# A change to a kernel

A Trainium2 kernel in Tile for eight cores. Each change is traced through the code before it is run; then its result is given, and at the end why.

## The inputs

From the reference program:

~~~python
D_MODEL = 1024
BATCH = 1
SEQ = 1024
DEPTH = 1
N_META = 16
CHUNK = 128
HGRN_HEADS = 4
HGRN_HEAD_DIM = 128
HGRN_WIDTH = HGRN_HEADS * HGRN_HEAD_DIM
CONV_GROUPS = 4
CONV_WIDTH_CH = 512
CONV_K = 3
MIX_WIDTH = HGRN_WIDTH + CONV_WIDTH_CH
IN_PROJ_WIDTH = 4 * HGRN_WIDTH + 3 * CONV_WIDTH_CH
N_EXPERTS = 64
TOP_K = 8
EXPERT_FF = 256
SHARED_FF = 256
ROUTED_SCALE = 2.5
EXPERT_BLOCK = 128
EPS = 1e-6
kernel_name = 'hymba_hgrn2_shortconv_moe'
_drawn_inputs = setup_float32
def setup_float32(seed: int = 0) -> dict:
    key = jax.random.key(0)
    ks = jax.random.split(key, 20)
    nrm = jax.random.normal
    return {
        'x': nrm(ks[0], (BATCH, SEQ, D_MODEL), jnp.float32),
        'meta_tokens': nrm(ks[1], (N_META, D_MODEL), jnp.float32),
        'norm_mix_g': 1.0 + 0.02 * nrm(ks[2], (DEPTH, D_MODEL), jnp.float32),
        'w_in': nrm(ks[3], (DEPTH, D_MODEL, IN_PROJ_WIDTH), jnp.float32) * D_MODEL ** -0.5,
        'lb_table': 0.5 * nrm(ks[4], (DEPTH + 1, HGRN_WIDTH), jnp.float32),
        'hgrn_norm_g': 1.0 + 0.02 * nrm(ks[5], (DEPTH, HGRN_WIDTH), jnp.float32),
        'conv_w': nrm(ks[6], (DEPTH, CONV_K, CONV_WIDTH_CH), jnp.float32) * CONV_K ** -0.5,
        'conv_norm_g': 1.0 + 0.02 * nrm(ks[7], (DEPTH, CONV_WIDTH_CH), jnp.float32),
        'w_out': nrm(ks[8], (DEPTH, MIX_WIDTH, D_MODEL), jnp.float32) * MIX_WIDTH ** -0.5,
        'norm_ffn_g': 1.0 + 0.02 * nrm(ks[9], (DEPTH, D_MODEL), jnp.float32),
        'w_router': nrm(ks[10], (DEPTH, D_MODEL, N_EXPERTS), jnp.float32) * D_MODEL ** -0.5,
        'router_bias': 0.01 * nrm(ks[11], (DEPTH, N_EXPERTS), jnp.float32),
        'w_gate_e': nrm(ks[12], (DEPTH, N_EXPERTS, D_MODEL, EXPERT_FF), jnp.float32) * D_MODEL ** -0.5,
        'w_up_e': nrm(ks[13], (DEPTH, N_EXPERTS, D_MODEL, EXPERT_FF), jnp.float32) * D_MODEL ** -0.5,
        'w_down_e': nrm(ks[14], (DEPTH, N_EXPERTS, EXPERT_FF, D_MODEL), jnp.float32) * EXPERT_FF ** -0.5,
        'w_gate_s': nrm(ks[15], (DEPTH, D_MODEL, SHARED_FF), jnp.float32) * D_MODEL ** -0.5,
        'w_up_s': nrm(ks[16], (DEPTH, D_MODEL, SHARED_FF), jnp.float32) * D_MODEL ** -0.5,
        'w_down_s': nrm(ks[17], (DEPTH, SHARED_FF, D_MODEL), jnp.float32) * SHARED_FF ** -0.5,
        'norm_final_g': 1.0 + 0.02 * nrm(ks[18], (D_MODEL,), jnp.float32),
    }
def setup_float32(seed=0):
    import zlib
    import numpy as np
    out = dict(_drawn_inputs(seed))
    spreads = {}
    factors = {}
    for name, (base, spread) in spreads.items():
        noise = np.random.default_rng([zlib.crc32(name.encode()), seed]).standard_normal(out[name].shape)
        drawn = base * np.exp(spread * noise) if base else spread * noise
        out[name] = __import__('jax').numpy.asarray(drawn.astype(out[name].dtype))
    for name, factor in factors.items():
        out[name] = (out[name] * factor).astype(out[name].dtype)
    return out
def setup_inputs():
    return {k: jnp.asarray(v).astype(jnp.bfloat16) for k, v in setup_float32(0).items()}
~~~

## The kernel

This version passes the check below. Parts that the changes do not touch are left out, as marked.

~~~python
import numpy as np
import concourse.bass as bass
from concourse import mybir
from concourse.kernels.custom_comms.mesh import (
    tile_mesh_allgather_device,
    tile_mesh_alltoall_device,
    tile_mesh_reducescatter_device,
)
F32 = mybir.dt.float32
F16 = mybir.dt.float16
BF16 = mybir.dt.bfloat16
U8 = mybir.dt.uint8
# ... lines 13 to 17 left out
PSUM = bass.MemoryType.PSUM
GROUPS = [list(range(8))]
# ... lines 20 to 22 left out
H = 16
NT = 512
T = H + NT
TOK = 1024
CAP = 192
NCH = CAP // 16
# ... lines 29 to 71 left out
def kernel(tc, ins, outs):
# ... lines 73 to 79 left out
    mask_d = nc.inline_tensor(m16, name="c_m16")
# ... lines 81 to 97 left out
    def after(ins, *deps):
        for d in deps:
            tc.add_manual_dep(
                ins.ins,
                d.ins.name,
                mybir.DependencyInfo(mybir.DependencyClass.Sync, mybir.DependencyReason.DATA),
                reason="pacing",
            )
        return ins
    with ExitStack() as st:
        P = st.enter_context(tc.tile_pool(name="const", bufs=1))
        W = st.enter_context(tc.tile_pool(name="wts", bufs=1))
        MX = ExitStack()
        M = MX.enter_context(tc.tile_pool(name="mix", bufs=1))
        MS = MX.enter_context(tc.tile_pool(name="mixs", bufs=2))
        xt = []
        for i in range(4):
            t = M.tile([128, 1024], BF16, name=f"xt{i}")
            nc.sync.dma_start(out=t[:], in_=x[bass.ds(s_half * 512 + i * 128, 128), :])
            xt.append(t)
        ident = P.tile([128, 128], F16, name="ident")
        nc.scalar.dma_start(out=ident[:], in_=ident_d[:, :])
        xh_m = M.tile([16, 1024], BF16, name="xh_m")
        xh_x = M.tile([16, 1024], BF16, name="xh_x")
        nc.scalar.dma_start(out=xh_m[:], in_=ins["meta_tokens"][:, :])
        nc.scalar.dma_start(out=xh_x[:], in_=x[496:512, :])
        halfm = P.tile([128, 1], F32, name="halfm")
        nc.sync.dma_start(out=halfm[:], in_=half_d[bass.ds(sp, 1)].rearrange("o p c -> (o p) c"))
# ... lines 126 to 135 stand in the diff
            nc.sync.dma_start(
                out=win[:, :, g, :],
# ... lines 138 to 144 stand in the diff
        nc.sync.dma_start(out=wout[:], in_=ins["w_out"][0].rearrange("(k p) n -> p k n", p=128))
        wr = W.tile([128, 8, 64], BF16, name="wr")
        nc.sync.dma_start(out=wr[:], in_=ins["w_router"][0].rearrange("(k p) n -> p k n", p=128))
        gffn = P.tile([128, 1024], BF16, name="gffn")
        nc.sync.dma_start(out=gffn[:], in_=ins["norm_ffn_g"][0:1, :].to_broadcast([128, 1024]))
        rbias = P.tile([128, 64], BF16, name="rbias")
        nc.sync.dma_start(out=rbias[:], in_=ins["router_bias"][0:1, :].to_broadcast([128, 64]))
        k16 = P.tile([128, c16.shape[1]], F16, name="k16")
        nc.sync.dma_start(out=k16[:], in_=c16_d[:, :])
# ... lines 154 to 168 stand in the diff
            b = pool.tile([128, 8, 256], BF16, name=f"wue{e}")
            c = pool.tile([128, 2, 1024], BF16, name=f"wde{e}")
            for t, n in ((a, "w_gate_e"), (b, "w_up_e"), (c, "w_down_e")):
                d = nc.sync.dma_start(out=t[:], in_=ins[n][0, e].rearrange("(k p) n -> p k n", p=128))
                after(d, *deps)
            wge.append(a)
            wue.append(b)
            wde.append(c)
# ... lines 177 to 182 left out
        one1 = P.tile([128, 1], F32, name="one1")
        nc.gpsimd.memset(one1[:], 1.0)
        epst = P.tile([128, 1], F32, name="epst")
        nc.gpsimd.memset(epst[:], EPS)
        z16 = P.tile([128, 512], F16, name="z16")
        nc.gpsimd.memset(z16[:], 0.0)
        h1 = P.tile([128, 1024], F32, name="h1")
        xT2 = P.tile([128, 8, 128], F16, name="xT2")
        xrow = P.tile([128, 1024], F16, name="xrow")
        gates = P.tile([128, 64], F16, name="gates")
        vT = P.tile([128, 32], F32, name="vT")
        def rstd_of(ss, n, dst):
            nc.scalar.activation(dst, ss, ACT.Ln, scale=1.0 / n, bias=epst[0 : dst.shape[0], :])
# ... lines 196 to 213 stand in the diff
                nc.vector.tensor_scalar_add(lb[:, 0:1], lb[:, 0:1], 1.0)
                nc.vector.reciprocal(lb[:, 0:1], lb[:, 0:1])
                nc.vector.tensor_scalar(lb[:, 1:2], lb[:, 0:1], -1.0, 1.0, op0=ALU.mult, op1=ALU.add)
# ... lines 217 to 249 stand in the diff
                        for k in range(8):
                            nc.tensor.matmul(
                                p_[:, j, 0 : a1 - a0],
                                lhsT=win[:, k, g, :],
                                rhs=xT[:, k, a0:a1],
                                start=(k == 0),
                                stop=(k == 7),
                            )
                    return p_
                def halves(t, p_, fn):
                    for j, (a0, a1) in enumerate(SPL):
                        fn(t[:, a0:a1], p_[:, j, 0 : a1 - a0])
                ez = M.tile([128, T], F32, name="ez")
                halves(ez, proj(1), lambda o, i_: nc.scalar.activation(o, i_, ACT.Exp, scale=-1.0))
                nc.scalar.activation(ez[:], ez[:], ACT.Ln, bias=one1[:])
                nc.scalar.activation(ez[:], ez[:], ACT.Exp, scale=-1.0)
                lf = M.tile([128, T], F32, name="lf")
                nc.scalar.activation(lf[:], ez[:], ACT.Ln, scale=omlb, bias=lbf)
                kk = M.tile([128, T], F32, name="kk")
                nc.vector.tensor_scalar(kk[:], ez[:], nomlb, omlb, op0=ALU.mult, op1=ALU.add)
                nc.vector.tensor_scalar_mul(kk[:, 0:H], kk[:, 0:H], hm1[:])
                b = M.tile([128, T], F32, name="b")
                nc.vector.tensor_tensor_scan(
                    b[:], one1[:, 0:1].to_broadcast([128, T]), lf[:], 0.0, op0=ALU.mult, op1=ALU.add
                )
                bx = b[:, H:T]
                kx = kk[:, H:T]
                b0 = b[:, H - 1 : H + 384 : 128]
                bend = b[:, H + 127 : T : 128]
                q = M.tile([128, T], F32, name="q")
                halves(q, proj(0), lambda o, i_: nc.scalar.copy(o, i_))
                qx = q[:, H:T]
                pvt = ps.tile([128, 4, 128], F32, name="b5")
                for i in range(4):
                    for k in range(8):
                        nc.tensor.matmul(
                            pvt[:, i, :],
                            lhsT=xT[:, k, H + i * 128 : H + (i + 1) * 128],
                            rhs=win[:, k, 2, :],
# ... lines 289 to 303 stand in the diff
                    bend.unsqueeze(2).to_broadcast([128, 4, 128]),
                    bx.rearrange("p (c t) -> p c t", c=4),
                    op=ALU.subtract,
                )
                nc.vector.tensor_tensor(
# ... lines 309 to 326 stand in the diff
                pdS = ps.tile([128, 4, 128], F32, name="b5")
                pdh = ps.tile([128, 128], F32, name="b7")
# ... lines 329 to 334 stand in the diff
                for c in range(4):
                    nc.vector.scalar_tensor_tensor(
                        S16[:] if c == 3 else S[:, c + 1, :],
                        S[:, c, :],
                        dcc[:, 0, c : c + 1],
                        pdS[:, c, :],
                        op0=ALU.mult,
                        op1=ALU.add,
# ... lines 343 to 371 stand in the diff
                            pA[s0 : s0 + L, c, s0 + L : s0 + 2 * L],
                            lhsT=kt_[:, n, :],
                            rhs=qt_[:, n, :],
# ... lines 375 to 389 stand in the diff
                    )
# ... lines 391 to 448 stand in the diff
                )
                Sall = M.tile([128, 4, 128], F16, name="Sall")
                for c in range(4):
# ... lines 452 to 477 stand in the diff
                sq = M.tile([128, 1024], BF16, name="sq2")
                for j in range(2):
                    for a in (1, 0):
                        for h in range(4):
# ... lines 482 to 488 left out
                for j in range(2):
                    js = slice(j * 512, (j + 1) * 512)
                    nc.vector.tensor_tensor(h1[:, js], po[:, j, :], xown[:, js], op=ALU.add)
                    nc.scalar.activation(sq[:, js], h1[:, js], ACT.Square, accum_out=ss2[:, j : j + 1])
                ss = MS.tile([128, 1], F32, name="ssx")
                nc.vector.tensor_add(ss[:], ss2[:, 0:1], ss2[:, 1:2])
                rs = MS.tile([128, 1], F32, name="rsx")
                rstd_of(ss[:], 1024, rs[:])
                pt = psD.tile([128, 8, 128], F16, name="pt")
                for j in range(2):
                    js = slice(j * 512, (j + 1) * 512)
                    nc.vector.scalar_tensor_tensor(
                        xrow[:, js], h1[:, js], rs[:], gffn[:, js], op0=ALU.mult, op1=ALU.mult
                    )
                    for k in range(j * 4, j * 4 + 4):
                        nc.tensor.transpose(pt[:, k, :], xrow[:, k * 128 : (k + 1) * 128], ident[:])
                    nc.vector.tensor_copy(xT2[:, j * 4 : j * 4 + 4, :], pt[:, j * 4 : j * 4 + 4, :])
                tile_mesh_allgather_device(
                    tc, rows_d[:, :], xrow[:], "R p f -> S (R p) f", replica_groups=GROUPS
# ... lines 508 to 512 left out
                nc.scalar.activation(sc[:], pl[:], ACT.Exp, scale=-1.0)
# ... lines 514 to 528 left out
                nc.vector.tensor_scalar(gates[:], mk[:], gsum[:], 2.5, op0=ALU.mult, op1=ALU.mult)
        with tc.tile_pool(name="moe", bufs=1) as Q, tc.tile_pool(name="moes", bufs=2) as QS:
            gR = Q.tile([128, 8, 8], F16, name="gR")
            tile_mesh_alltoall_device(
                tc, gR[:], gates[:].rearrange("p (s e) -> p s e", s=8), replica_groups=GROUPS
            )
            tc.keep_in_program_order(nc.scalar.preload_act_table_set("silu_and_others"))
            rowi = Q.tile([128, 2, 8], U32, name="rowi")
            rowg = Q.tile([128, 2, 8], U32, name="rowg")
            RW = Q.tile([128, 2, 2, 8], F32, name="RW")
            with tc.tile_pool(name="psI", bufs=1, space=PSUM) as psI:
                ps = psI.tile([128, 4, 128], F32, name="pgu0")
                for j in range(4):
                    w = wgs if j < 2 else wus
                    for k in range(8):
                        nc.tensor.matmul(
                            ps[:, j, :],
# ... lines 546 to 550 left out
                sl = Q.tile([128, 2, 128], F32, name="sl")
                nc.scalar.activation(sl[:], ps[:, 0:2, :], ACT.Silu)
                hs = Q.tile([128, 2, 128], BF16, name="hs")
                nc.vector.tensor_tensor(hs[:], sl[:], ps[:, 2:4, :], op=ALU.mult)
                pd = psI.tile([128, 2, 512], F32, name="pds")
                for j in range(2):
                    for f in range(2):
                        nc.tensor.matmul(
                            pd[:, j, :],
                            lhsT=hs[:, f, :],
                            rhs=wds[:, f, j * 512 : (j + 1) * 512],
                            start=(f == 0),
                            stop=(f == 1),
                        )
# ... lines 565 to 572 stand in the diff
                    after(
                        nc.scalar.dma_start(
                            out=part_d[lo:hi, :].rearrange("(r p) c -> p r c", p=128),
                            in_=zt[:].unsqueeze(1).to_broadcast([128, 4, 1024]),
                        ),
                        g_ms,
                    )
                after(nc.scalar.dma_start(out=part_d[TOK : TOK + 128, :], in_=zt[:]), g_ms)
                after(nc.scalar.dma_start(out=part_d[TOK + 128 : TOK + CAP, :], in_=zt[0 : CAP - 128, :]), g_ms)
                pp = psI.tile([128, 8, 8], F32, name="pp")
                nc.tensor.matmul(pp[:], lhsT=C16("tri"), rhs=Ms[:], start=True, stop=False)
                for tt in range(7):
                    nc.tensor.matmul(
                        pp[:, tt + 1 : 8, :],
                        lhsT=C16("ones"),
                        rhs=Ms[:, tt : tt + 1, :].to_broadcast([128, 7 - tt, 8]),
# ... lines 589 to 591 left out
                pos = Q.tile([128, 64], I32, name="pos")
                nc.vector.scalar_tensor_tensor(
# ... lines 594 to 597 left out
                    op0=ALU.mult,
                    op1=ALU.add,
                )
                jp = Q.tile([128, 64], I32, name="jp")
                nc.vector.tensor_scalar(jp[:], pos[:], 15, None, op0=ALU.bitwise_and)
                jc = Q.tile([128, 64], I32, name="jc")
                nc.vector.tensor_scalar(jc[:], pos[:], 4, None, op0=ALU.arith_shift_right)
                A = Q.tile([128, 64, 16], F16, name="A")
# ... lines 606 to 620 left out
                nc.vector.tensor_tensor(
                    B[:, :, 0, :, :],
                    B0v,
                    C16("tok8").unsqueeze(2).unsqueeze(3).to_broadcast([128, 8, 8, NCH]),
                    op=ALU.mult,
                )
                nc.vector.tensor_tensor(
                    B[:, :, 1, :, :], B0v, gR[:].unsqueeze(3).to_broadcast([128, 8, 8, NCH]), op=ALU.mult
                )
                pD = psI.tile([128, 2, 8, NCH], F32, name="pDi")
                for tt in range(8):
                    nc.tensor.matmul(
                        pD[:],
# ... lines 634 to 638 left out
                Dm = Q.tile([128, 2, 8, NCH], F16, name="Dm")
                nc.vector.tensor_tensor(
                    Dm[:],
                    pD[:],
                    C16("emask").unsqueeze(1).unsqueeze(3).to_broadcast([128, 2, 8, NCH]),
                    op=ALU.mult,
# ... lines 645 to 647 left out
                LM = Q.tile([128, 2, 8, NCH], F32, name="LM")
                nc.vector.tensor_tensor(
                    LM[:],
                    pL[:],
                    C32("cmask").unsqueeze(1).unsqueeze(2).to_broadcast([128, 2, 8, NCH]),
                    op=ALU.mult,
                )
                for b_, (c0, c1) in enumerate(((0, 8), (8, NCH))):
# ... lines 656 to 662 stand in the diff
                    RW[:, 0],
                    0.0,
                    C32("dump").unsqueeze(2).to_broadcast([128, 2, 8]),
                    op0=ALU.is_equal,
                    op1=ALU.mult,
                )
                nc.vector.tensor_tensor(rowi[:], t3[:], t2[:], op=ALU.add)
            with tc.tile_pool(name="psE", bufs=1, space=PSUM) as psE:
# ... lines 671 to 674 left out
                xrt = [
                    [Q.tile([128, 1024], F16, name=f"xr{b_}_{i}") for b_ in range(2)] for i in range(3)
                ]
                hbuf = [Q.tile([128, 2, 256], BF16, name=f"h_{i}") for i in range(2)]
                for i in range(2):
                    nc.gpsimd.memset(hbuf[i][:, :, CAP:256], 0.0)
                def gather(e):
                    xr[e] = []
                    for b_, (r0, n) in enumerate(BLK):
                        g = xrt[e % 3][b_]
                        nc.gpsimd.indirect_dma_start(
# ... lines 686 to 688 left out
                            in_offset=bass.IndirectOffsetOnAxis(ap=rowg[:, b_, e : e + 1], axis=0),
# ... lines 690 to 692 left out
                def transp(e):
                    g = QS.tile([128, 8, CAP], F16, name="xg")
                    for h in range(2):
                        pt = psE.tile([128, 4, 2, 128], F16, name=f"pt{h}")
                        for k in range(4):
                            kk_ = h * 4 + k
                            for b_, (r0, n) in enumerate(BLK):
                                nc.tensor.transpose(
                                    pt[:, k, b_, :],
                                    xr[e][b_][:, kk_ * 128 : (kk_ + 1) * 128],
                                    ident[:],
                                )
                        src = pt[:].rearrange("p k b j -> p k (b j)")[:, :, 0:CAP]
                        if h == 0:
                            nc.vector.tensor_copy(g[:, 0:4, :], src)
                        else:
                            nc.scalar.copy(g[:, 4:8, :], src)
                    xg[e] = g
                def gate_up(e):
                    pg = psE.tile([128, 2, CAP], F32, name="pg")
                    pu = psE.tile([128, 2, CAP], F32, name="pu")
                    for w, p_ in ((wge[e], pg), (wue[e], pu)):
# ... lines 715 to 719 left out
                                    rhs=xg[e][:, k, :],
                                    start=(k == 0),
                                    stop=(k == 7),
                                )
# ... lines 724 to 730 stand in the diff
                        pd = psF.tile([128, 2, 512], F32, name=f"pd{b_}")
                        for j in range(2):
                            for f in range(2):
                                nc.tensor.matmul(
# ... lines 735 to 744 left out
                        else:
                            nc.scalar.mul(ye[0:n, :], pd[0:n].rearrange("p a b -> p (a b)"), g_)
                        sc_ = nc.gpsimd.indirect_dma_start(
# ... lines 748 to 751 left out
                            compute_op=ALU.add,
                        )
                        if b_ == 1:
                            tc.declare_no_dep(sc_.ins, first.ins, reason="the two row blocks of an expert are disjoint")
                        else:
# ... lines 757 to 762 stand in the diff
                for e in range(8):
                    if e + 1 < 8:
                        gate_up(e + 1)
# ... lines 766 to 770 left out
            aR = Q.tile([128, 8, 1024], BF16, name="aR")
            tile_mesh_alltoall_device(
                tc, aR[:], part_d[0:TOK, :], "R (S p) c -> S p R c", replica_groups=GROUPS
            )
            tc.keep_in_program_order(nc.scalar.preload_act_table_set("natural_log_exp_and_others"))
            identb2 = Q.tile([128, 128], BF16, name="identb2")
            nc.vector.tensor_copy(identb2[:], ident[:])
            with tc.tile_pool(name="psG", bufs=1, space=PSUM) as psG:
# ... lines 779 to 789 left out
            sq = Q.tile([128, 1024], F32, name="sqf")
            ss = QS.tile([128, 1], F32, name="ssf")
            nc.scalar.activation(sq[:], h1[:], ACT.Square, accum_out=ss[:])
            rs = QS.tile([128, 1], F32, name="rsf")
            rstd_of(ss[:], 1024, rs[:])
            of = Q.tile([128, 1024], BF16, name="of")
            nc.vector.scalar_tensor_tensor(of[:], h1[:], rs[:], gfin[:], op0=ALU.mult, op1=ALU.mult)
            oA = Q.tile([128, 8, 1024], BF16, name="aR")
            tile_mesh_allgather_device(tc, oA[:], of[:], "R p f -> S p R f", replica_groups=GROUPS)
            nc.sync.dma_start(out=out[0].rearrange("(r p) n -> p r n", p=128), in_=oA[:])
~~~

## The check

Each version is built for the chip and then run in the instruction-level simulator with its race detector on. The run must end, and the outputs must be finite and agree with the reference within bounds. A version can fail by a data race, a semaphore race, a deadlock, NaN or inf, wrong values, a read of memory that it has not written, or a refusal by the build. The simulator fills memory that was never written with NaN and refuses most reads of bytes that still belong to an earlier tile. Tile gives a tile its slot at its first write; tiles of one tag take their slots in the order in which the code first writes them, while other ready work may be reordered; a deadlock over slots is found when the kernel is built.

## Change 1, to the kernel above

~~~diff
--- before.py
+++ after.py
@@ -126,10 +126,10 @@
         vecs = P.tile([32, 128], BF16, name="vecs")
         nc.vector.memset(vecs[:], 0.0)
         nc.scalar.dma_start(out=vecs[0:8, :], in_=ins["norm_mix_g"][0].rearrange("(k p) -> k p", p=128))
-        nc.scalar.dma_start(out=vecs[16:18, :], in_=ins["lb_table"][:, :])
-        nc.scalar.dma_start(out=vecs[18:19, :], in_=ins["hgrn_norm_g"][:, :])
-        nc.scalar.dma_start(out=vecs[19:20, :], in_=ins["conv_norm_g"][:, :])
-        nc.scalar.dma_start(out=vecs[20:23, :], in_=ins["conv_w"][0])
+        nc.gpsimd.dma_start(out=vecs[16:18, :], in_=ins["lb_table"][:, :])
+        nc.gpsimd.dma_start(out=vecs[18:19, :], in_=ins["hgrn_norm_g"][:, :])
+        nc.gpsimd.dma_start(out=vecs[19:20, :], in_=ins["conv_norm_g"][:, :])
+        nc.gpsimd.dma_start(out=vecs[20:23, :], in_=ins["conv_w"][0])
         win = M.tile([128, 8, 7, 128], BF16, name="win")
         win_d = ins["w_in"][0].rearrange("(k p) (g h c) -> p k g h c", p=128, g=7, h=4)
         for g in (1, 0, 2, 5, 6, 4, 3):
@@ -138,7 +138,7 @@
                 in_=win_d[:, :, g, bass.ds(s_head, 1), :].rearrange("p k o c -> p k (o c)"),
             )
         mask = P.tile([128, 128], U8, name="mask")
-        nc.scalar.dma_start(out=mask[:], in_=mask_d[:, :])
+        nc.sync.dma_start(out=mask[:], in_=mask_d[:, :])
         xown = P.tile([128, 1024], BF16, name="xown")
         nc.sync.dma_start(out=xown[:], in_=x[bass.ds(sp * 128, 128), :])
         wout = M.tile([128, 8, 1024], BF16, name="wout")
@@ -154,15 +154,18 @@
         k32 = P.tile([128, c32.shape[1]], F32, name="k32")
         nc.sync.dma_start(out=k32[:], in_=c32_d[:, :])
         wgs = W.tile([128, 8, 256], BF16, name="wgs")
-        nc.sync.dma_start(out=wgs[:], in_=ins["w_gate_s"][0].rearrange("(k p) n -> p k n", p=128))
         wus = W.tile([128, 8, 256], BF16, name="wus")
-        nc.sync.dma_start(out=wus[:], in_=ins["w_up_s"][0].rearrange("(k p) n -> p k n", p=128))
         wds = W.tile([128, 2, 1024], BF16, name="wds")
-        nc.sync.dma_start(out=wds[:], in_=ins["w_down_s"][0].rearrange("(k p) n -> p k n", p=128))
         gfin = P.tile([128, 1024], BF16, name="gfin")
-        nc.sync.dma_start(
-            out=gfin[:], in_=ins["norm_final_g"].rearrange("(o n) -> o n", o=1).to_broadcast([128, 1024])
-        )
+        def load_shared(*deps):
+            for t, n in ((wgs, "w_gate_s"), (wus, "w_up_s"), (wds, "w_down_s")):
+                after(nc.sync.dma_start(out=t[:], in_=ins[n][0].rearrange("(k p) n -> p k n", p=128)), *deps)
+            after(
+                nc.sync.dma_start(
+                    out=gfin[:], in_=ins["norm_final_g"].rearrange("(o n) -> o n", o=1).to_broadcast([128, 1024])
+                ),
+                *deps,
+            )
         wge, wue, wde = [], [], []
         def load_expert(pool, e, *deps):
             a = pool.tile([128, 8, 256], BF16, name=f"wge{e}")
@@ -196,18 +199,50 @@
             nc.scalar.activation(dst, dst, ACT.Exp, scale=-0.5)
         with MX:
             xT = M.tile([128, 8, T], F16, name="xT")
-            with tc.tile_pool(name="psM", bufs=1, space=PSUM) as ps:
+            with tc.tile_pool(name="psM", bufs=1, space=PSUM) as ps, tc.manual_schedule(
+                engines={mybir.EngineType.PE, mybir.EngineType.Activation, mybir.EngineType.DVE}
+            ):
+                SPL = ((0, H + 256), (H + 256, T))
+                def warm(n):
+                    wps = ps.tile([128, 512], F32, name="b6")
+                    for _ in range(n):
+                        nc.tensor.matmul(wps[:], lhsT=z16[:, 0:128], rhs=z16[:], start=True, stop=True)
+                warm(14)
+                hm1 = M.tile([128, 1], F32, name="hm1")
+                nc.vector.tensor_scalar(hm1[:], halfm[:], -1.0, 1.0, op0=ALU.mult, op1=ALU.add)
                 xh = M.tile([16, 1024], BF16, name="xh")
-                hm1 = M.tile([128, 1], F32, name="hm1")
-                nc.gpsimd.tensor_scalar(hm1[:], halfm[:], -1.0, 1.0, op0=ALU.mult, op1=ALU.add)
-                nc.gpsimd.tensor_scalar_mul(xh[:], xh_m[:], hm1[0:16, :])
-                nc.gpsimd.tensor_scalar_mul(xh_x[:], xh_x[:], halfm[0:16, :])
-                nc.gpsimd.tensor_add(xh[:], xh[:], xh_x[:])
-                pv = ps.tile([128, 32], BF16, name="b5")
+                nc.vector.tensor_scalar_mul(xh[:], xh_m[:], hm1[0:16, :])
+                nc.vector.scalar_tensor_tensor(
+                    xh[:], xh_x[:], halfm[0:16, :], xh[:], op0=ALU.mult, op1=ALU.add
+                )
                 identb = M.tile([32, 32], BF16, name="identb")
                 nc.vector.tensor_copy(identb[:], ident[0:32, 0:32])
-                nc.tensor.transpose(pv[:], vecs[:], identb[:])
-                nc.vector.tensor_copy(vT[:], pv[:])
+                for n_, i in enumerate((1, 2, 0, 3, 4)):
+                    src = xh if i == 0 else xt[i - 1]
+                    n = 16 if i == 0 else 128
+                    ss = MS.tile([128, 1], F32, name="ss", bufs=4)
+                    sq = MS.tile([128, 1024], BF16, name="sq", bufs=1)
+                    nc.scalar.activation(sq[0:n, :], src[0:n, :], ACT.Square, accum_out=ss[0:n, :])
+                    rs = MS.tile([128, 1], F32, name="rs", bufs=4)
+                    rstd_of(ss[0:n, :], 1024, rs[0:n, :])
+                    xn = MS.tile([128, 1024], F16, name="xn")
+                    nc.vector.tensor_scalar_mul(xn[0:n, :], src[0:n, :], rs[0:n, :])
+                    pt = ps.tile([128, 8, 128], F16, name=f"b{7 + n_ % 2}")
+                    for k in range(8):
+                        nc.tensor.transpose(pt[:, k, 0:n], xn[0:n, k * 128 : (k + 1) * 128], ident[0:n, 0:n])
+                    if n_ == 0:
+                        pv = ps.tile([128, 32], BF16, name="b5")
+                        nc.tensor.transpose(pv[:], vecs[:], identb[:])
+                        nc.vector.tensor_copy(vT[:], pv[:])
+                    if n_ < 3:
+                        warm(3)
+                    c0 = 0 if i == 0 else H + (i - 1) * 128
+                    nc.vector.tensor_tensor(
+                        xT[:, :, c0 : c0 + n],
+                        pt[:, :, 0:n],
+                        vT[:, 0:8].unsqueeze(2).to_broadcast([128, 8, n]),
+                        op=ALU.mult,
+                    )
                 lb = M.tile([128, 4], F32, name="lb")
                 nc.vector.tensor_sub(lb[:, 0:1], vT[:, 17:18], vT[:, 16:17])
                 nc.scalar.activation(lb[:, 0:1], lb[:, 0:1], ACT.Exp)
@@ -217,33 +252,6 @@
                 nc.vector.tensor_scalar_mul(lb[:, 2:3], lb[:, 1:2], -1.0)
                 nc.vector.tensor_scalar_max(lb[:, 3:4], lb[:, 0:1], 4.5e-5)
                 omlb, nomlb, lbf = lb[:, 1:2], lb[:, 2:3], lb[:, 3:4]
-                for i in (1, 2, 0, 3, 4):
-                    src = xh if i == 0 else xt[i - 1]
-                    n = 16 if i == 0 else 128
-                    ss = MS.tile([128, 1], F32, name="ss", bufs=4)
-                    if i in (2, 4):
-                        sq = MS.tile([128, 1024], BF16, name="sqv", bufs=1)
-                        nc.vector.scalar_tensor_tensor(
-                            sq[0:n, :], src[0:n, :], 1.0, src[0:n, :], op0=ALU.mult, op1=ALU.mult, accum_out=ss[0:n, :]
-                        )
-                    else:
-                        sq = MS.tile([128, 1024], BF16, name="sq", bufs=1)
-                        nc.scalar.activation(sq[0:n, :], src[0:n, :], ACT.Square, accum_out=ss[0:n, :])
-                    rs = MS.tile([128, 1], F32, name="rs", bufs=4)
-                    rstd_of(ss[0:n, :], 1024, rs[0:n, :])
-                    xn = MS.tile([128, 1024], F16, name="xn")
-                    nc.vector.tensor_scalar_mul(xn[0:n, :], src[0:n, :], rs[0:n, :])
-                    pt = ps.tile([128, 8, 128], F16, name=f"b{7 + i % 2}")
-                    for k in range(8):
-                        nc.tensor.transpose(pt[:, k, 0:n], xn[0:n, k * 128 : (k + 1) * 128], ident[0:n, 0:n])
-                    c0 = 0 if i == 0 else H + (i - 1) * 128
-                    nc.vector.tensor_tensor(
-                        xT[:, :, c0 : c0 + n],
-                        pt[:, :, 0:n],
-                        vT[:, 0:8].unsqueeze(2).to_broadcast([128, 8, n]),
-                        op=ALU.mult,
-                    )
-                SPL = ((0, H + 256), (H + 256, T))
                 def proj(g):
                     p_ = ps.tile([128, 2, 512], F32, name="pp", bufs=2)
                     for j, (a0, a1) in enumerate(SPL):
@@ -289,15 +297,17 @@
                             start=(k == 0),
                             stop=(k == 7),
                         )
-                vv = M.tile([128, 4, 128], F16, name="vv")
-                nc.scalar.copy(vv[:], pvt[:])
                 pvh = ps.tile([16, 128], F32, name="b6")
                 for k in range(8):
                     nc.tensor.matmul(
                         pvh[:], lhsT=xT[:, k, 0:H], rhs=win[:, k, 2, :], start=(k == 0), stop=(k == 7)
                     )
+                vv = M.tile([128, 4, 128], F16, name="vv")
+                nc.scalar.copy(vv[:], pvt[:])
                 vh = M.tile([16, 128], F16, name="vh")
                 nc.scalar.copy(vh[:], pvh[:])
+                u = M.tile([128, T], F32, name="u")
+                halves(u, proj(5), lambda o, i_: nc.scalar.copy(o, i_))
                 ed = M.tile([128, T], F32, name="ed")
                 nc.vector.tensor_tensor(
                     ed[:, H:T].rearrange("p (c t) -> p c t", c=4),
@@ -309,18 +319,47 @@
                     ed[:, 0:H], b[:, H - 1 : H].to_broadcast([128, H]), b[:, 0:H], op=ALU.subtract
                 )
                 nc.scalar.activation(ed[:], ed[:], ACT.Exp)
+                LV = (64, 32, 16)
+                lev = {}
+                for L in LV:
+                    nb = NT // (2 * L)
+                    bv = bx.rearrange("p (n a l) -> p n a l", a=2, l=L)
+                    ref = bv[:, :, 0, L - 1 : L].to_broadcast([128, nb, L])
+                    ek = M.tile([128, nb, L], F32, name=f"ek{L}")
+                    eq = M.tile([128, nb, L], F32, name=f"eq{L}")
+                    nc.gpsimd.tensor_tensor(eq[:], bv[:, :, 1, :], ref, op=ALU.subtract)
+                    lev[L] = (ek, eq, nb, bv, ref)
+                def lev_sub(L):
+                    ek, eq, nb, bv, ref = lev[L]
+                    nc.vector.tensor_tensor(ek[:], ref, bv[:, :, 0, :], op=ALU.subtract)
+                def lev_exp(L):
+                    ek, eq, nb, bv, ref = lev[L]
+                    nc.scalar.activation(ek[:], ek[:], ACT.Exp)
+                    nc.scalar.activation(eq[:], eq[:], ACT.Exp)
+                def lev_mul(L):
+                    ek, eq, nb, bv, ref = lev[L]
+                    kv = kx.rearrange("p (n a l) -> p n a l", a=2, l=L)
+                    qv = qx.rearrange("p (n a l) -> p n a l", a=2, l=L)
+                    kt_ = M.tile([128, nb, L], F16, name=f"kt{L}")
+                    qt_ = M.tile([128, nb, L], F16, name=f"qt{L}")
+                    nc.vector.tensor_mul(kt_[:], ek[:], kv[:, :, 0, :])
+                    nc.gpsimd.tensor_mul(qt_[:], eq[:], qv[:, :, 1, :])
+                    return kt_, qt_
+                lev_sub(64)
                 dcc = M.tile([128, 2, 4], F32, name="dcc")
                 nc.vector.tensor_tensor(dcc[:, 0, :], bend, b0, op=ALU.subtract)
                 nc.vector.tensor_tensor(
                     dcc[:, 1, :], b0, b[:, H - 1 : H].to_broadcast([128, 4]), op=ALU.subtract
                 )
-                nc.scalar.activation(dcc[:], dcc[:], ACT.Exp)
                 kh = M.tile([128, T], F16, name="kh")
                 nc.vector.tensor_mul(kh[:], ed[:], kk[:])
+                nc.scalar.activation(dcc[:], dcc[:], ACT.Exp)
+                lev_exp(64)
                 pkt = ps.tile([128, 5, 128], F16, name="b6")
                 for c in range(4):
                     nc.tensor.transpose(pkt[:, c, :], kh[:, H + c * 128 : H + (c + 1) * 128], ident[:])
                 nc.tensor.transpose(pkt[0:16, 4, :], kh[:, 0:H], ident[:])
+                lev_sub(32)
                 khT = M.tile([128, 5, 128], F16, name="khT")
                 nc.vector.tensor_copy(khT[:, 0:4, :], pkt[:, 0:4, :])
                 nc.vector.tensor_copy(khT[0:16, 4, :], pkt[0:16, 4, :])
@@ -329,6 +368,9 @@
                 nc.tensor.matmul(pdh[:], lhsT=khT[0:16, 4, :], rhs=vh[:], start=True, stop=True)
                 for c in range(4):
                     nc.tensor.matmul(pdS[:, c, :], lhsT=khT[:, c, :], rhs=vv[:, c, :], start=True, stop=True)
+                lev_sub(16)
+                lev_exp(32)
+                pcv = proj(6)
                 S = M.tile([128, 5, 128], F32, name="S")
                 S16 = M.tile([128, 128], F16, name="S16")
                 nc.vector.tensor_copy(S[:, 0, :], pdh[:])
@@ -343,29 +385,50 @@
                     )
                 stR = M.tile([128, 8, 128], F16, name="stR")
                 tile_mesh_allgather_device(tc, stR[:], S16[:], "R p f -> S p R f", replica_groups=GROUPS)
+                for j, (a0, a1) in enumerate(SPL):
+                    nc.vector.tensor_tensor(u[:, a0:a1], u[:, a0:a1], pcv[:, j, 0 : a1 - a0], op=ALU.mult)
+                kq = {64: lev_mul(64)}
+                lev_exp(16)
+                bv = bx.rearrange("p (n l) -> p n l", l=16)
+                ref = bv[:, :, 7:8].to_broadcast([128, 32, 16])
+                ekd = M.tile([128, 32, 16], F32, name="ekd")
+                eqd = M.tile([128, 32, 16], F32, name="eqd")
+                nc.vector.tensor_tensor(ekd[:], ref, bv, op=ALU.subtract)
+                kq[32] = lev_mul(32)
+                qe = M.tile([128, 4, 128], F32, name="qe")
+                nc.gpsimd.tensor_tensor(
+                    qe[:],
+                    bx.rearrange("p (c t) -> p c t", c=4),
+                    b0.unsqueeze(2).to_broadcast([128, 4, 128]),
+                    op=ALU.subtract,
+                )
+                nc.scalar.activation(eqd[:], ekd[:], ACT.Exp, scale=-1.0)
+                nc.scalar.activation(ekd[:], ekd[:], ACT.Exp)
+                pb = proj(4)
+                yc = M.tile([128, NT], F32, name="yc")
+                nc.vector.tensor_scalar_mul(yc[:], u[:, H - 2 : T - 2], vT[:, 20:21])
+                kq[16] = lev_mul(16)
+                nc.gpsimd.tensor_mul(eqd[:], eqd[:], qx.rearrange("p (n l) -> p n l", l=16))
+                nc.vector.scalar_tensor_tensor(
+                    yc[:], u[:, H - 1 : T - 1], vT[:, 21:22], yc[:], op0=ALU.mult, op1=ALU.add
+                )
+                nc.vector.tensor_mul(ekd[:], ekd[:], kx.rearrange("p (n l) -> p n l", l=16))
+                nc.scalar.activation(qe[:], qe[:], ACT.Exp)
+                nc.vector.scalar_tensor_tensor(
+                    yc[:], u[:, H:T], vT[:, 22:23], yc[:], op0=ALU.mult, op1=ALU.add
+                )
+                for j, (a0, a1) in enumerate(SPL):
+                    o0 = max(a0, H)
+                    ysl = slice(o0 - H, a1 - H)
+                    nc.vector.tensor_tensor(yc[:, ysl], yc[:, ysl], pb[:, j, o0 - a0 : a1 - a0], op=ALU.mult)
                 pA = ps.tile([128, 4, 128], F32, name="b8")
-                pD = ps.tile([128, 4, 128], F32, name="b7")
                 nc.tensor.matmul(
                     pA[:].rearrange("p c t -> p (c t)"), lhsT=z16[:, 0:128], rhs=z16[:], start=True, stop=True
                 )
-                for L in (64, 32, 16):
-                    nb = NT // (2 * L)
-                    bv = bx.rearrange("p (n a l) -> p n a l", a=2, l=L)
-                    kv = kx.rearrange("p (n a l) -> p n a l", a=2, l=L)
-                    qv = qx.rearrange("p (n a l) -> p n a l", a=2, l=L)
-                    ref = bv[:, :, 0, L - 1 : L].to_broadcast([128, nb, L])
-                    ek = MS.tile([128, nb, L], F32, name="ekl")
-                    eq = MS.tile([128, nb, L], F32, name="eql")
-                    nc.vector.tensor_tensor(ek[:], ref, bv[:, :, 0, :], op=ALU.subtract)
-                    nc.gpsimd.tensor_tensor(eq[:], bv[:, :, 1, :], ref, op=ALU.subtract)
-                    nc.scalar.activation(ek[:], ek[:], ACT.Exp)
-                    nc.scalar.activation(eq[:], eq[:], ACT.Exp)
-                    kt_ = MS.tile([128, nb, L], F16, name="ktl")
-                    qt_ = MS.tile([128, nb, L], F16, name="qtl")
-                    nc.vector.tensor_mul(kt_[:], ek[:], kv[:, :, 0, :])
-                    nc.gpsimd.tensor_mul(qt_[:], eq[:], qv[:, :, 1, :])
+                for L in LV:
+                    kt_, qt_ = kq[L]
                     per = 128 // (2 * L)
-                    for n in range(nb):
+                    for n in range(NT // (2 * L)):
                         c, j = n // per, n % per
                         s0 = j * 2 * L
                         nc.tensor.matmul(
@@ -375,15 +438,14 @@
                             start=True,
                             stop=True,
                         )
-                bv = bx.rearrange("p (n l) -> p n l", l=16)
-                ref = bv[:, :, 7:8].to_broadcast([128, 32, 16])
-                ekd = M.tile([128, 32, 16], F32, name="ekd")
-                eqd = M.tile([128, 32, 16], F32, name="eqd")
-                nc.vector.tensor_tensor(ekd[:], ref, bv, op=ALU.subtract)
-                nc.scalar.activation(eqd[:], ekd[:], ACT.Exp, scale=-1.0)
-                nc.scalar.activation(ekd[:], ekd[:], ACT.Exp)
-                nc.vector.tensor_mul(ekd[:], ekd[:], kx.rearrange("p (n l) -> p n l", l=16))
-                nc.gpsimd.tensor_mul(eqd[:], eqd[:], qx.rearrange("p (n l) -> p n l", l=16))
+                pg_ = proj(3)
+                eg = M.tile([128, NT], F32, name="eg")
+                for j, (a0, a1) in enumerate(SPL):
+                    o0 = max(a0, H)
+                    nc.scalar.activation(eg[:, o0 - H : a1 - H], pg_[:, j, o0 - a0 : a1 - a0], ACT.Exp, scale=-1.0)
+                nc.scalar.activation(eg[:], eg[:], ACT.Ln, bias=one1[:])
+                nc.scalar.activation(eg[:], eg[:], ACT.Exp, scale=-1.0)
+                pD = ps.tile([128, 4, 128], F32, name="b7")
                 for c in range(4):
                     nc.tensor.matmul(
                         pD[:, c, :], lhsT=ekd[:, c * 8 : c * 8 + 8, :], rhs=eqd[:, c * 8 : c * 8 + 8, :], start=True, stop=True
@@ -391,58 +453,20 @@
                 Sc = M.tile([128, 4, 128], F16, name="Sc")
                 nc.scalar.copy(Sc[:], pA[:])
                 nc.vector.copy_predicated(Sc[:], mask[:].unsqueeze(1).to_broadcast([128, 4, 128]), pD[:])
-                qe = M.tile([128, 4, 128], F32, name="qe")
-                nc.gpsimd.tensor_tensor(
-                    qe[:],
-                    bx.rearrange("p (c t) -> p c t", c=4),
-                    b0.unsqueeze(2).to_broadcast([128, 4, 128]),
-                    op=ALU.subtract,
-                )
-                nc.scalar.activation(qe[:], qe[:], ACT.Exp)
                 qh = M.tile([128, 4, 128], F16, name="qh")
                 nc.gpsimd.tensor_mul(qh[:], qe[:], qx.rearrange("p (c t) -> p c t", c=4))
+                for j, (a0, a1) in enumerate(SPL):
+                    o0 = max(a0, H)
+                    gsl = slice(o0 - H, a1 - H)
+                    nc.vector.scalar_tensor_tensor(
+                        eg[:, gsl], eg[:, gsl], vT[:, 18:19], pg_[:, j, o0 - a0 : a1 - a0], op0=ALU.mult, op1=ALU.mult
+                    )
                 def groupnorm(pss, src, n, dst):
                     sq = MS.tile([128, NT], BF16, name="gsq", bufs=1)
                     nc.scalar.activation(sq[:], src, ACT.Square)
                     nc.tensor.matmul(pss[:], lhsT=onesb[:], rhs=sq[:], start=True, stop=True)
                     nc.scalar.activation(dst, pss[:], ACT.Ln, scale=1.0 / n, bias=epst[:])
                     nc.scalar.activation(dst, dst, ACT.Exp, scale=-0.5)
-                u = M.tile([128, T], F32, name="u")
-                halves(u, proj(5), lambda o, i_: nc.scalar.copy(o, i_))
-                pcv = proj(6)
-                for j, (a0, a1) in enumerate(SPL):
-                    nc.vector.tensor_tensor(u[:, a0:a1], u[:, a0:a1], pcv[:, j, 0 : a1 - a0], op=ALU.mult)
-                yc = M.tile([128, NT], F32, name="yc")
-                y1 = M.tile([128, NT], F32, name="ez")
-                y2 = M.tile([128, NT], F32, name="lf")
-                nc.scalar.mul(yc[:], u[:, H - 2 : T - 2], vT[:, 20:21])
-                nc.scalar.mul(y1[:], u[:, H - 1 : T - 1], vT[:, 21:22])
-                nc.gpsimd.tensor_scalar_mul(y2[:], u[:, H:T], vT[:, 22:23])
-                nc.gpsimd.tensor_add(y1[:], y1[:], yc[:])
-                nc.gpsimd.tensor_add(yc[:], y1[:], y2[:])
-                bs = M.tile([128, T], F32, name="ed")
-                halves(bs, proj(4), lambda o, i_: nc.scalar.copy(o, i_))
-                nc.gpsimd.tensor_mul(yc[:], yc[:], bs[:, H:T])
-                gs = M.tile([128, T], F32, name="gs")
-                halves(gs, proj(3), lambda o, i_: nc.scalar.copy(o, i_))
-                eg = M.tile([128, NT], F32, name="eg")
-                nc.scalar.activation(eg[:], gs[:, H:T], ACT.Exp, scale=-1.0)
-                nc.scalar.activation(eg[:], eg[:], ACT.Ln, bias=one1[:])
-                nc.scalar.activation(eg[:], eg[:], ACT.Exp, scale=-1.0)
-                nc.gpsimd.tensor_mul(eg[:], eg[:], gs[:, H:T])
-                pcn = ps.tile([128, NT], F32, name="b6")
-                rc = M.tile([128, NT], F32, name="rr")
-                groupnorm(pcn, yc[:], 128, rc[:])
-                yS = M.tile([128, 2, 8, 128], F16, name="yS")
-                nc.gpsimd.tensor_scalar_mul(yc[:], yc[:], vT[:, 19:20])
-                nc.gpsimd.tensor_mul(
-                    yS[:, 1, 0:4, :],
-                    yc[:].rearrange("p (j t) -> p j t", j=4),
-                    rc[:].rearrange("p (j t) -> p j t", j=4),
-                )
-                nc.gpsimd.tensor_copy(yS[:, 1, 4:8, :], yS[:, 1, 0:4, :])
-                yR = M.tile([128, 2, 8, 128], F16, name="yR")
-                tile_mesh_alltoall_device(tc, yR[:, 1], yS[:, 1], replica_groups=GROUPS)
                 Sin = M.tile([128, 128], F32, name="Sin")
                 nc.vector.tensor_scalar_mul(
                     Sin[:], stR[:, bass.ds(v_head, 1), :].rearrange("p o f -> p (o f)"), halfm[:]
@@ -452,26 +476,45 @@
                     g_st = nc.vector.scalar_tensor_tensor(
                         Sall[:, c, :], Sin[:], dcc[:, 1, c : c + 1], S[:, c, :], op0=ALU.mult, op1=ALU.add
                     )
+                load_shared(g_st)
                 pO = ps.tile([128, 4, 128], F32, name="b5")
                 for c in range(4):
                     nc.tensor.matmul(pO[:, c, :], lhsT=vv[:, c, :], rhs=Sc[:, c, :], start=True, stop=False)
                     nc.tensor.matmul(pO[:, c, :], lhsT=Sall[:, c, :], rhs=qh[:, c, :], start=False, stop=True)
                 pOf = pO[:].rearrange("p c t -> p (c t)")
-                ro = M.tile([128, NT], F32, name="rr")
-                pcn2 = ps.tile([128, NT], F32, name="b6")
+                yS = M.tile([128, 2, 8, 128], F16, name="yS")
+                yR = M.tile([128, 2, 8, 128], F16, name="yR")
+                pcn = ps.tile([128, NT], F32, name="b6")
+                rc = M.tile([128, NT], F32, name="rc")
+                groupnorm(pcn, yc[:], 128, rc[:])
+                ro = M.tile([128, NT], F32, name="ro")
+                pcn2 = ps.tile([128, NT], F32, name="b8")
                 groupnorm(pcn2, pOf, 128, ro[:])
+                nc.vector.scalar_tensor_tensor(
+                    yS[:, 1, 0:4, :],
+                    yc[:].rearrange("p (j t) -> p j t", j=4),
+                    vT[:, 19:20],
+                    rc[:].rearrange("p (j t) -> p j t", j=4),
+                    op0=ALU.mult,
+                    op1=ALU.mult,
+                )
+                nc.gpsimd.tensor_copy(yS[:, 1, 4:8, :], yS[:, 1, 0:4, :])
+                tile_mesh_alltoall_device(tc, yR[:, 1], yS[:, 1], replica_groups=GROUPS)
                 oe = M.tile([128, NT], F32, name="oe")
-                nc.vector.scalar_tensor_tensor(oe[:], pOf, vT[:, 18:19], eg[:], op0=ALU.mult, op1=ALU.mult)
-                nc.vector.tensor_tensor(yS[:, 0, 0:4, :], ro[:].rearrange("p (j t) -> p j t", j=4), oe[:].rearrange("p (j t) -> p j t", j=4), op=ALU.mult)
-                nc.gpsimd.tensor_tensor(yS[:, 0, 4:8, :], ro[:].rearrange("p (j t) -> p j t", j=4), oe[:].rearrange("p (j t) -> p j t", j=4), op=ALU.mult)
+                nc.vector.tensor_tensor(oe[:], pOf, eg[:], op=ALU.mult)
+                nc.vector.tensor_tensor(
+                    yS[:, 0, 0:4, :],
+                    ro[:].rearrange("p (j t) -> p j t", j=4),
+                    oe[:].rearrange("p (j t) -> p j t", j=4),
+                    op=ALU.mult,
+                )
+                nc.vector.tensor_copy(yS[:, 0, 4:8, :], yS[:, 0, 0:4, :])
+                warm(16)
                 tile_mesh_alltoall_device(tc, yR[:, 0], yS[:, 0], replica_groups=GROUPS)
             yL = M.tile([128, 2, 4, 128], F16, name="yL")
             nc.vector.tensor_copy(yL[:, 1], yR[:, 1, bass.ds(v_half4, 4), :])
             g_y = nc.vector.tensor_copy(yL[:, 0], yR[:, 0, bass.ds(v_half4, 4), :])
-            load_expert(W, 0, g_st)
-            load_expert(W, 1, g_y)
-            for e in range(2, 4):
-                load_expert(W, e, g_y)
+            load_expert(W, 0, g_y)
             with tc.tile_pool(name="psD", bufs=1, space=PSUM) as psD:
                 po = psD.tile([128, 2, 512], F32, name="po")
                 ss2 = M.tile([128, 2], F32, name="ss2")
@@ -565,8 +608,6 @@
                 nc.vector.tensor_tensor(h1[:], h1[:], pd[:].rearrange("p a b -> p (a b)"), op=ALU.add)
                 Ms = Q.tile([128, 8, 8], F16, name="Ms")
                 g_ms = nc.vector.tensor_scalar(Ms[:], gR[:], 0.0, None, op0=ALU.is_gt)
-                for e in (4, 5, 6, 7):
-                    load_expert(Q, e, g_ms)
                 zt = Q.tile([128, 1024], BF16, name="zt")
                 nc.gpsimd.memset(zt[:], 0.0)
                 for lo, hi in ((0, TOK // 2), (TOK // 2, TOK)):
@@ -656,7 +697,7 @@
                     nc.vector.reduce_sum(RW[:, :, b_, :], LM[:, :, :, c0:c1], axis=mybir.AxisListType.X)
                 t3 = Q.tile([128, 2, 8], F32, name="t3")
                 nc.vector.tensor_scalar(t3[:], RW[:, 0], 0.125, -1.0, op0=ALU.mult, op1=ALU.add)
-                nc.vector.tensor_scalar_max(rowg[:], t3[:], 0.0)
+                g_rw = nc.vector.tensor_scalar_max(rowg[:], t3[:], 0.0)
                 t2 = Q.tile([128, 2, 8], F32, name="t2")
                 nc.vector.scalar_tensor_tensor(
                     t2[:],
@@ -724,7 +765,9 @@
                     s_ = QS.tile([128, 2, CAP], F32, name="s_")
                     nc.scalar.activation(s_[:], pg[:], ACT.Silu)
                     h_ = hbuf[e % 2]
-                    nc.vector.tensor_tensor(h_[:, :, 0:CAP], s_[:], pu[:], op=ALU.mult)
+                    g_h = nc.vector.tensor_tensor(h_[:, :, 0:CAP], s_[:], pu[:], op=ALU.mult)
+                    if e + 3 < 8:
+                        load_expert(W if e == 0 else Q, e + 3, g_h)
                     hx[e] = h_
                 def down(e):
                     for b_, (r0, n) in enumerate(BLK):
@@ -757,6 +800,8 @@
                             first = sc_
                 for e in range(3):
                     gather(e)
+                load_expert(W, 1, g_rw)
+                load_expert(W, 2, g_rw)
                 transp(0)
                 gate_up(0)
                 transp(1)
~~~

### Trace

**Step 1. Inventory, in diff order.**
- Vec loads: four DMAs into `vecs` rows 16 to 22 move to the gpsimd queue. `mask` moves to sync.
- Shared weights: `wgs`, `wus`, `wds`, `gfin` are filled by `load_shared(*deps)`.
- Mixer head: `tc.manual_schedule` covers PE, Activation and DVE. `warm` writes tag `b6`. `hm1` and `xh` move to vector, the norm loop moves above `lb`, and the `sqv` branch goes.
- Middle: `vv` is copied after the `pvh` matmuls, and `u` is filled earlier. Levels get their own `ek/eq/kt/qt{L}` tiles in M. `dcc` Exp goes below `kh`, and `pcv` is produced early.
- Convolution and gate: `yc` by vector chain, `pb` and `pg_` read from PSUM, `eg` carries the norm scale, `pD` allocated later.
- Tail: `rr` splits into `rc` and `ro`, `pcn2` goes to `b8`, the conv alltoall moves later, `warm(16)` is added.
- Experts: 0 after `g_y`; 1 and 2 after `g_rw`; 3 to 7 after `g_h` in `gate_up`.

**Step 2. Vec and mask loads.** Does `vecs` have unwritten rows when transposed? `nc.vector.memset(vecs[:], 0.0)` covers all 32 rows, and the DMAs write rows 0–7 and 16–22 in bf16 without a cast. Tile orders the memset, DMAs and transpose by their overlaps. The queue change alters no bytes.

**Step 3. Shared loads.** Who writes `wgs` before the Silu block reads it? `load_shared(g_st)` is traced in the mixer, ahead of the psI matmuls, and its loop writes all three. `gfin` is written there too and read at the end. `g_st` is bound by the `Sall` loop just above, its last trip c=3. `g_st` does not need these weights, so no cycle arises.

**Step 4. PSUM tags under a fixed order.** Could a first write precede the last read of the older tile of its tag? The budget is b5, b6, b7, b8 at one bank each and `pp` at 2 buffers × 2 banks, so 8 banks.
- b5: `pv` (read into `vT`), `pvt` (read into `vv`), `pdS` (read in the S loop), `pO`. Each read is written before the next tile.
- b6: `warm(14)`, three `warm(3)` tiles, `pvh` (read into `vh`), `pkt` (read into `khT`), `pcn` (read by Ln in `groupnorm`), `warm(16)`. The warm tiles have only PE writers.
- b7: norm trips n_=0, 2, 4, then `pdh` (read into S[:,0]), then `pD`.
- b8: trips 1, 3, then `pA` (read into `Sc`), then `pcn2`.
- pp: proj 1, 0, 5, 6, 4, 3 use slots 0, 1, 0, 1, 0, 1. `proj(3)` needs slot 1 from `pcv`, whose last reads are the `u` multiplications above `proj(4)`. `pb` is read before `proj(3)` but needs no release.

Every old tile's final access stands earlier in program order, so the three fixed streams share a valid order and no slot cycle appears.

**Step 5. Norm loop.** Does trip n_=0 use `vT` before its write? Its transposes go to b7, then `pv` is transposed and `nc.vector.tensor_copy(vT[:], pv[:])` precedes the multiplication. `identb` is copied before the loop. For n_=2, i=0: n=16, c0=0, and `pt[:, :, 0:16]` is exactly what the transposes fill. The last trip, i=4, writes columns 400 to 527, and T is 528. `xn` rotates with its reads already written.

The `xh` operation computes `xh_x*halfm + xh` from inputs at partition 0, so the two-quadrant hazard is absent. It gives the former sum with a rounding removed.

**Step 6. Levels.** Is any `ek` exponentiated before it is subtracted? Order: sub64, exp64, sub32, sub16, exp32, mul64, exp16, mul32, mul16. Each `lev_sub(L)` precedes `lev_exp(L)`, and each `eq` is written by gpsimd when the dictionary is made. Shapes: L=64 has nb=4, L=32 has 8, L=16 has 16, always 256 elements. `lev` stores its own `bv` and `ref`, so the later rebinding does not reach them. For L=16 the matmul loop runs n=0 (c=0, s0=0), n=7 (c=1, s0=96), n=15 (c=3, s0=96); `kq` holds all three keys.

**Step 7. In-place exponentials.** `eqd` reads `ekd` with scale -1.0 before `ekd` is overwritten, both on Activation, and vector multiplies `ekd` afterwards. `qe` is written on gpsimd, exponentiated, then read for `qh`. `dcc` is exponentiated before the S loop uses `dcc[:, 0, ...]`. These data edges go to Tile.

**Step 8. Convolution and gate values.** For j=0: a0=0, a1=272, o0=16, `ysl` 0 to 256, `pb` columns 16 to 272. For j=1: `ysl` 256 to 512, `pb` columns 0 to 256. All 512 outputs are covered. Taps use `u` from 14, 15 and 16 with rows 20, 21, 22 of `vT`, as in the removed chain.

`eg` becomes sigmoid(g) × norm scale × g, and `oe = pOf * eg` then equals the old product. Each vector operation has at most one PSUM tensor input, which respects the Trainium skill's PSUM page; `vT` is an F32 scalar in SBUF. `yS[:, 1]` is `yc*vT19*rc`, unchanged.

**Step 9. PSUM sharing.** Could Activation and DVE collide on `pO`? Square reads it on Activation and `oe` on DVE. By Tile's rule, same-bank pairs of two engines within a tensor are serialized, reads included. `pg_` reads are further tied through `eg`. `pA`'s covering zero matmul still precedes its blocks, each `start=True, stop=True`, so cleared bits lose no partial sum.

**Step 10. Space.** M changes by +9216 (levels) and +2048 (`rc` and `ro` for `rr`), minus 2112 (`gs`); MS by −6144 and −2048 (`sqv`). Net is +960 bytes. Visible tiles, with four experts in W, are W 62464, M about 118364, MS 7216, and P about 16652 with `onesb` taken as 256. That is 204696 against about 208 KiB. `k16`, `k32` and router tiles have sizes left out; the visible table slices look like hundreds of bytes to a few KiB. It is tight, but nothing printed exceeds it.

**Step 11. Experts.** Do list positions match? The append order is 0, then 1 and 2, then `gate_up(0)` adds 3, `gate_up(1)` adds 4, and so on to `gate_up(4)` adding 7. Each index exists before `gate_up(e)` reads it. Expert 3 in W and 4 to 7 in Q match the earlier split. Load e+3 waits on h of e, which needs load e and earlier loads but no later one: no cycle on sync. `g_rw` does not need experts 1 or 2.

**Step 12. Collectives.** The state allgather, then the conv alltoall, then the HGRN alltoall stand in the same order on all cores. The conv send follows both writes of `yS[:, 1]`; the other writes the disjoint `yR[:, 0]`. The collective bodies are not printed.

**Step 13. Weighing.** No printed access lacks a writer, and no slot order reverses. The riskiest new access is the reuse of `pcv`'s pp slot by `proj(3)` under fixed order, closed by the `u` multiplications standing before `proj(4)`. Remaining doubt lies in the tight space and the unseen handling of collectives under `manual_schedule`. The forecast is a pass.

Verdict before the run: it passes the check (chance of passing: 77 in 100).

### Result

The version passed the check.

## Why change 1 passed

A near version deadlocked:

~~~text
concourse.bass_interp.DeadlockException: Deadlock detected!
Tile b6_395 (needed by I-396, InstMatmult from kernel.py::302) is waiting for a slot of tag 'b6' (without tag= or offset=, a tile's tag is its name) of pool 'psM' (bufs=1); all of that tag's slots are held by b6_181.
If the tiles on a line above must be live at the same time, raise bufs= for their tag or give some of them another tag.
Core 0, ins I-397, InstMatmult from kernel.py::302 deadlocked waiting for instruction I-396, InstMatmult from kernel.py::302 to start in instruction I-397
[cut]
~~~

From that version to this one:

~~~diff
--- before.py
+++ after.py
@@ -204,6 +204,6 @@
             ):
                 SPL = ((0, H + 256), (H + 256, T))
-                wps = ps.tile([128, 512], F32, name="b6")
                 def warm(n):
+                    wps = ps.tile([128, 512], F32, name="b6")
                     for _ in range(n):
                         nc.tensor.matmul(wps[:], lhsT=z16[:, 0:128], rhs=z16[:], start=True, stop=True)
~~~

The place where the near version broke is tag `b6` in pool `psM` with `bufs=1`. One slot serves the tiles written in `warm(14)`, three `warm(3)` calls, `pvh`, `pkt`, `pcn` and `warm(16)`.

The deciding line is `wps = ps.tile([128, 512], F32, name="b6")` placed inside `warm`. Each call makes its own tile, whose last access is that call's last matmul. The slot is therefore free when `pvh` is first written. `pvh` and `pkt` end with the copies into `vh` and `khT`, and `pcn` with the Ln in `groupnorm`, each before the next `b6` tile.

In the near version the tile was made once, above `def warm(n)`. `warm(16)`, near the end of the mixer, still wrote it, so it could not be released until after that call. The first other `b6` tile needed the slot earlier. The message shows this: `b6_395`, needed by the matmul I-396, waits while `b6_181` holds every slot. Counted from the hunk header `+297`, line 302 is the matmul of the `pvh` loop, so `b6_395` is `pvh`; the only `b6` tile written before it in the near version is the hoisted `wps`, so that is `b6_181`. `warm(16)` stands after the `pvh` matmuls in the PE order fixed by `tc.manual_schedule`, so the wait could not end.

The rule, that a tile is released only after all its accessors, comes from Tile's release generation; the message confirms it. No chip run is shown.

The trace in hindsight. The forecast was right. Step 4 decided it: it lists "three `warm(3)` tiles" and each following `b6` tile with the read that ends it, which holds because `wps` is made per call. Step 13 named the `pcv` slot of `pp` as the riskiest access; the near run failed on `b6`, a tag step 4 had already closed.

No step's conclusion is found false; step 8 has one slip, since 20, 21 and 22 are rows of `vecs` but columns of `vT`. The sums of step 10 recount to 960 and 204696. That step assumed 256 bytes for `onesb` and guessed the left-out tables; the pass settles that the build found space. Step 12 rested on collective bodies that are not printed; the pass settles them for the simulator only.

To carry over. When a helper that writes a tile of a `bufs=1` tag is called before and after other tiles of that tag, check whether it makes its tile per call or keeps one made outside. A tile made outside holds the slot until the last call, and the tiles between cannot start where a fixed engine order keeps that call after them.
